# A change to a kernel

A Trainium2 kernel in Tile for eight cores. Each change is traced through the code before it is run; then its result is given, and at the end why.

## The inputs

From the reference program:

~~~python
D_MODEL = 2048
BATCH = 1
SEQ = 256
DEPTH = 1
CHUNK = 64
HEAD_DIM = 64
A_Q_HEADS = D_MODEL // 2 // HEAD_DIM
A_KV_HEADS = A_Q_HEADS // 8
A_GROUP = A_Q_HEADS // A_KV_HEADS
A_WINDOW = 128
A_WINDOW_CHUNKS = A_WINDOW // CHUNK
B_HEADS = D_MODEL // 2 // HEAD_DIM
B_LEFT_CHUNKS = 8
B_REL_CLIP = 256
T5_BUCKETS = 32
T5_MAX_DIST = 128
D_FF = -(-8 * D_MODEL // (3 * 256)) * 256
A_QW = A_Q_HEADS * HEAD_DIM
A_KVW = A_KV_HEADS * HEAD_DIM
B_W = B_HEADS * HEAD_DIM
IN_COLS = A_QW + 2 * A_KVW + 3 * B_W + 2 * D_MODEL
EPS = 1e-6
NEG = -1e30
kernel_name = 'hybrid_swa_sink_chunk_relbias_block'
_drawn_inputs = setup_float32
def setup_float32(seed: int = 0) -> dict:
    key = jax.random.key(0)
    ks = jax.random.split(key, 17)
    def nrm(k, shape, scale):
        return jax.random.normal(k, shape, jnp.float32) * scale
    return {
        'x': nrm(ks[0], (BATCH, SEQ, D_MODEL), 1.0),
        'norm_mix_g': 1.0 + nrm(ks[1], (DEPTH, D_MODEL), 0.02),
        'w_in': nrm(ks[2], (DEPTH, D_MODEL, IN_COLS), D_MODEL ** -0.5),
        'q_norm_a': 1.0 + nrm(ks[3], (DEPTH, HEAD_DIM), 0.02),
        'k_norm_a': 1.0 + nrm(ks[4], (DEPTH, HEAD_DIM), 0.02),
        'sink_a': nrm(ks[5], (DEPTH, A_Q_HEADS), 1.0),
        't5_bias': nrm(ks[6], (T5_BUCKETS, A_Q_HEADS), 0.3),
        'q_norm_b': 1.0 + nrm(ks[7], (DEPTH, HEAD_DIM), 0.02),
        'k_norm_b': 1.0 + nrm(ks[8], (DEPTH, HEAD_DIM), 0.02),
        'rel_bias_b': nrm(ks[9], (DEPTH, B_HEADS, 2 * B_REL_CLIP + 1), 0.3),
        'w_branch_a': nrm(ks[10], (DEPTH, A_QW, D_MODEL), A_QW ** -0.5),
        'w_branch_b': nrm(ks[11], (DEPTH, B_W, D_MODEL), B_W ** -0.5),
        'w_out': nrm(ks[12], (DEPTH, D_MODEL, D_MODEL), D_MODEL ** -0.5),
        'norm_ffn_g': 1.0 + nrm(ks[13], (DEPTH, D_MODEL), 0.02),
        'w_ffn_gate': nrm(ks[14], (DEPTH, D_MODEL, D_FF), D_MODEL ** -0.5),
        'w_ffn_up': nrm(ks[15], (DEPTH, D_MODEL, D_FF), D_MODEL ** -0.5),
        'w_ffn_down': nrm(ks[16], (DEPTH, D_FF, D_MODEL), D_FF ** -0.5),
    }
def setup_float32(seed=0):
    import zlib
    import numpy as np
    out = dict(_drawn_inputs(seed))
    spreads = {}
    factors = {'norm_mix_g': 8.0,
     'q_norm_a': 8.0,
     'k_norm_a': 8.0,
     'sink_a': 8.0,
     'q_norm_b': 8.0,
     'k_norm_b': 8.0,
     'norm_ffn_g': 3.788}
    for name, (base, spread) in spreads.items():
        noise = np.random.default_rng([zlib.crc32(name.encode()), seed]).standard_normal(out[name].shape)
        drawn = base * np.exp(spread * noise) if base else spread * noise
        out[name] = __import__('jax').numpy.asarray(drawn.astype(out[name].dtype))
    for name, factor in factors.items():
        out[name] = (out[name] * factor).astype(out[name].dtype)
    return out
def setup_inputs():
    return {k: jnp.asarray(v).astype(jnp.bfloat16) for k, v in setup_float32(0).items()}
~~~

## The kernel

This version passes the check below.

~~~python
import ml_dtypes
import numpy as np
import concourse.bass as bass
from concourse import mybir
AX = ("core_a", "core_b", "hbm")
BF = mybir.dt.bfloat16
F16 = mybir.dt.float16
F32 = mybir.dt.float32
I32 = mybir.dt.int32
ALU = mybir.AluOpType
ACT = mybir.ActivationFunctionType
XY = mybir.AxisListType
ET = mybir.EngineType
EPS = 1e-6
NEG = -1e30
def input_shard_spec():
    return {
        "w_branch_a": (None, None, AX),
        "w_branch_b": (None, None, AX),
        "w_out": (None, None, AX),
        "w_ffn_gate": (None, None, AX),
        "w_ffn_up": (None, None, AX),
        "w_ffn_down": (None, None, AX),
        "norm_ffn_g": (None, AX),
    }
def _bucket_onehot():
    rel = np.arange(-256, 128)
    nb, max_exact = 16, 8
    ret = (rel > 0).astype(np.int32) * nb
    n = np.abs(rel)
    large = max_exact + (
        np.log(np.maximum(n, 1) / max_exact) / np.log(128 / max_exact) * (nb - max_exact)
    ).astype(np.int32)
    large = np.minimum(large, nb - 1)
    b = ret + np.where(n < max_exact, n, large)
    return (b[None, :] == np.arange(32)[:, None]).astype(ml_dtypes.bfloat16)
def _masks():
    m = np.zeros((2, 128, 256), np.float32)
    m[0, :64, 192:] = NEG
    m[1, :64, 192:] = NEG
    m[1, :64, :64] = NEG
    m[1, 64:, :128] = NEG
    return m[:, ::-1].astype(ml_dtypes.bfloat16)
def kernel(tc, ins, outs):
    nc = tc.nc
    PE, DVE, AC, PL, SP = nc.tensor, nc.vector, nc.scalar, nc.gpsimd, nc.sync
    G = [list(range(8))]
    out = outs[0]
    eye = np.eye(128, dtype=np.float32)
    c_ident = nc.inline_tensor(
        np.concatenate([eye, eye[::-1]], 1).astype(ml_dtypes.bfloat16), name="c_ident"
    )
    c_onehot = nc.inline_tensor(_bucket_onehot(), name="c_onehot")
    c_masks = nc.inline_tensor(_masks(), name="c_masks")
    fl = np.zeros((8, 2), np.float32)
    fl[:4, 0] = 1.0
    fl[4:, 1] = 1.0
    c_flags = nc.inline_tensor(fl, name="c_flags")
    e_dram = nc.dram_tensor("e_dram", [4, 384], BF)
    def ids(e):
        pid = e.partition_id()
        a = pid // 4
        g = pid % 4
        return pid, a, g
    def within(v, lo, hi):
        return nc.s_assert_within(
            v, lo, hi,
            skip_runtime_bounds_check_because="one of the two terms is always zero: pid // 4 is 0 or 1",
        )
    sp_pid, sp_a, sp_g = ids(SP)
    offq = 1280 + sp_g * 256 - sp_a * 1280
    offk = (1 - sp_a) * (1280 + sp_g * 256) + 1024
    offv = (1 - sp_a) * (2304 + sp_g * 256) + 1024
    dv_pid, dv_a, dv_g = ids(DVE)
    win = ins["w_in"][0].rearrange("(k p) n -> p k n", p=128)
    x = ins["x"][0].rearrange("(t p) d -> p t d", p=128)
    sb = tc.sbuf_pool(name="sb", bufs=1)
    tmp = tc.sbuf_pool(name="tmp", bufs=2)
    ps = tc.psum_pool(name="ps", bufs=1)
    with sb as sb, tmp as tmp, ps as ps, tc.manual_schedule(engines={ET.PE, ET.SP, ET.DVE, ET.Activation}):
        def bank(tag="acc", dt=F32, shape=None, bufs=None):
            return ps.tile(
                shape or [128, 512], dt, tag=tag, name=tag,
                bufs=bufs or {"acc": 4, "tp": 2, "pd": 2}[tag],
            )
        oT_all = sb.tile([128, 8, 2, 256], BF, name="oT_all")
        mT_all = sb.tile([128, 8, 2, 256], BF, name="mT_all")
        hT_all = sb.tile([128, 8, 2, 256], BF, name="hT_all")
        ss_all = sb.tile([128, 8, 2], F32, name="ss_all")
        act_all = sb.tile([128, 5, 8, 256], BF, name="act_all")
        acth_all = sb.tile([128, 9, 256], BF, name="acth_all")
        out_all = sb.tile([128, 2, 8, 256], BF, name="out_all")
        shared = [oT_all, mT_all, hT_all, ss_all, act_all, acth_all, out_all]
        zt = sb.tile([128, 256], BF, name="zt")
        DVE.memset(zt[:], 0.0)
        wz = bank()
        for i in range(18):
            PE.matmul(wz[:, 0:256], zt[:, 0:128], zt[:], start=True, stop=True)
        onesb = sb.tile([128, 1], BF, name="onesb")
        DVE.memset(onesb[:], 1.0)
        onesf = sb.tile([128, 128], F32, name="onesf")
        DVE.memset(onesf[:], 1.0)
        warm = sb.tile([128, 1], F32, name="warm")
        DVE.memset(warm[:], 0.0)
        ident2 = sb.tile([128, 256], BF, name="ident2")
        AC.dma_start(out=ident2[:], in_=c_ident[:, :])
        ident = ident2[:, 0:128]
        flip = ident2[:, 128:256]
        par = sb.tile([16, 128], BF, name="par")
        AC.dma_start(out=par[:], in_=ins["norm_mix_g"][0].rearrange("(k p) -> k p", p=128))
        oneh = sb.tile([32, 384], BF, name="oneh")
        AC.dma_start(out=oneh[:], in_=c_onehot[:, :])
        AC.activation(warm[:], warm[:], ACT.Exp)
        xs = sb.tile([128, 2, 2048], BF, name="xs", tag="xs")
        for j in range(4):
            SP.dma_start(
                out=xs[:, :, j * 512 : (j + 1) * 512], in_=x[:, :, j * 512 : (j + 1) * 512]
            )
        wqkv = sb.tile([128, 3, 16, 256], BF, name="wqkv", tag="wqkv")
        def load_sec(s, off, k, n=4):
            return SP.dma_start(
                out=wqkv[:, s, k : k + n, :], in_=win[:, k : k + n, bass.ds(off, 256)]
            )
        load_sec(0, offk, 0)
        load_sec(0, offk, 4)
        flags = sb.tile([128, 2], F32, name="flags")
        SP.dma_start(
            out=flags[:], in_=c_flags[bass.ds(sp_pid, 1), :].partition_broadcast(128)
        )
        t5s = sb.tile([32, 4], BF, name="t5s")
        SP.dma_start(out=t5s[:], in_=ins["t5_bias"][:, bass.ds(sp_g * 4, 4)])
        load_sec(0, offk, 8)
        rbs = sb.tile([4, 384], BF, name="rbs")
        SP.dma_start(out=rbs[:], in_=ins["rel_bias_b"][0, bass.ds(sp_g * 4, 4), 0:384])
        load_sec(0, offk, 12)
        load_sec(1, offq, 0)
        load_sec(1, offq, 4)
        par2 = sb.tile([6, 128], BF, name="par2")
        for i, n in enumerate(("q_norm_a", "k_norm_a", "q_norm_b", "k_norm_b")):
            src = ins[n][0:1, :]
            dup = bass.AP(src.tensor, src.offset, [[64, 1], [0, 2], [1, 64]])
            PL.dma_start(
                out=par2[2 + i : 3 + i, :].rearrange("o (r d) -> o r d", r=2), in_=dup
            )
        PL.dma_start(out=par2[0:2, :], in_=ins["norm_ffn_g"][0].rearrange("(k p) -> k p", p=128))
        hds, kos, vos = [], [], []
        for j in range(4):
            hds.append(DVE.snap(within((1 - dv_a) * j + dv_a * (dv_g // 2), 0, 3)))
            kos.append(DVE.snap(within((1 - dv_a) * (64 * j) + dv_a * (dv_g // 2) * 64, 0, 192)))
            vos.append(
                DVE.snap(within((1 - dv_a) * (64 * j) + dv_a * (128 + (dv_g // 2) * 64), 0, 192))
            )
        touch = sb.tile([128, 8], BF, name="touch")
        DVE.tensor_copy(touch[:], zt[:, bass.ds(kos[0], 8)])
        tp = bank("tp", BF, [128, 1024])
        PE.transpose(tp[:, 0:16], par[:, :], ident[0:16, 0:16])
        prm = sb.tile([128, 16], F32, name="prm")
        DVE.tensor_copy(prm[:], tp[:, 0:16])
        xT = sb.tile([128, 16, 256], F16, name="xT")
        ssx = sb.tile([128, 2, 4], F32, name="ssx")
        prmb = prm[:].rearrange("p (k o) -> p k o", o=1)
        for q in range(8):
            tp = bank(("tp", "pd", "acc", "tp")[q % 4], BF, [128, 1024])
            for i in range(2):
                k = 2 * q + i
                for t in range(2):
                    PE.transpose(
                        tp[:, i * 256 + t * 128 : i * 256 + t * 128 + 128],
                        xs[:, t, k * 128 : (k + 1) * 128], ident,
                    )
            if q % 2 == 0:
                DVE.tensor_tensor(
                    xT[:, 2 * q : 2 * q + 2, :],
                    tp[:, 0:512].rearrange("p (k r) -> p k r", k=2),
                    prmb[:, 2 * q : 2 * q + 2, :].to_broadcast([128, 2, 256]), ALU.mult,
                )
            else:
                for i in range(2):
                    k = 2 * q + i
                    AC.activation(
                        xT[:, k, :], tp[:, i * 256 : (i + 1) * 256], ACT.Copy, scale=prm[:, k : k + 1]
                    )
        def squares():
            for j in range(4):
                for t in range(2):
                    junk = tmp.tile([128, 512], BF, name="junk", tag="junk%d" % t)
                    xj = xs[:, t, j * 512 : (j + 1) * 512]
                    if t == 0:
                        AC.activation(junk[:], xj, ACT.Square, accum_out=ssx[:, t, j : j + 1])
                    else:
                        DVE.scalar_tensor_tensor(
                            junk[:], xj, 1.0, xj, ALU.mult, ALU.mult, accum_out=ssx[:, t, j : j + 1]
                        )
        def rsqrt(dst, z, n):
            y = dst
            DVE.tensor_scalar(
                y.bitcast(I32), z.bitcast(I32), -0.5, float(0x5F3759DF), ALU.mult, ALU.add
            )
            for _ in range(2):
                a = tmp.tile([128, n], F32, name="nwt", tag="nwt%d" % n)
                DVE.tensor_mul(a[:], y, y)
                DVE.scalar_tensor_tensor(a[:], a[:], -0.5, z, ALU.mult, ALU.mult)
                DVE.scalar_tensor_tensor(y, a[:], 1.5, y, ALU.add, ALU.mult)
        def sect(s):
            p = bank()
            def part(k0, k1):
                for k in range(k0, k1):
                    for t in range(2):
                        PE.matmul(
                            p[:, t * 256 : (t + 1) * 256], xT[:, k, t * 128 : (t + 1) * 128],
                            wqkv[:, s, k, :], start=(k == 0 and t == 0), stop=(k == 15),
                            skip_group_check=True,
                        )
            return p, part
        def rnorm(p, nm):
            sq = tmp.tile([128, 512], BF, name="sq")
            AC.activation(sq[:], p[:], ACT.Square)
            ssq = sb.tile([128, 2, 4], F32, name="ssq" + nm)
            DVE.reduce_sum(ssq[:], sq[:].rearrange("p (t h d) -> p t h d", t=2, h=4), XY.X)
            z = sb.tile([128, 2, 4], F32, name="z" + nm)
            DVE.scalar_tensor_tensor(
                z[:], ssq[:], 1.0 / 64,
                epsx[:].rearrange("p (t o) -> p t o", o=1).to_broadcast([128, 2, 4]),
                ALU.mult, ALU.add,
            )
            r = sb.tile([128, 2, 4], F32, name="r" + nm)
            rsqrt(r[:].rearrange("p t h -> p (t h)"), z[:].rearrange("p t h -> p (t h)"), 8)
            return r
        def transposed(src, nm, gain):
            tp = bank("tp", F16, [128, 1024])
            for c in range(2):
                for t in range(2):
                    PE.transpose(
                        tp[:, c * 256 + t * 128 : c * 256 + (t + 1) * 128],
                        src[:, t, c * 128 : (c + 1) * 128], identh[:],
                    )
            o = sb.tile([128, 2, 256], F16, name=nm)
            v = tp[:, 0:512].rearrange("p (c r) -> p c r", c=2)
            if gain is None:
                DVE.tensor_copy(o[:], v)
            else:
                DVE.tensor_scalar(o[:], v, gain, None, ALU.mult)
            return o
        pk, kpart = sect(0)
        kpart(0, 8)
        t5f = sb.tile([32, 4], BF, name="t5f")
        DVE.tensor_scalar(t5f[:], t5s[:], flags[0:32, 1:2], None, ALU.mult)
        selb = sb.tile([4, 4], BF, name="selb")
        DVE.tensor_scalar(selb[:], ident[0:4, 0:4], flags[0:4, 0:1], None, ALU.mult)
        ep = bank()
        PE.matmul(ep[0:4, 0:384], t5f[:], oneh[:], start=True, stop=False)
        PE.matmul(ep[0:4, 0:384], selb[:], rbs[:], start=False, stop=True)
        es = sb.tile([4, 384], BF, name="es")
        DVE.tensor_copy(es[:], ep[0:4, 0:384])
        squares()
        SP.dma_start(out=e_dram[:, :], in_=es[:])
        load_sec(1, offq, 8)
        load_sec(1, offq, 12)
        maskt = sb.tile([128, 256], BF, name="maskt")
        SP.dma_start(
            out=maskt[:],
            in_=c_masks[bass.ds(sp_a, 1), :, :].rearrange("o p c -> (o p) c"),
        )
        sinkb = sb.tile([128, 4], BF, name="sinkb")
        SP.dma_start(
            out=sinkb[:], in_=ins["sink_a"][0:1, bass.ds(sp_g * 4, 4)].partition_broadcast(128)
        )
        load_sec(2, offv, 0)
        ub = sb.tile([128, 4, 257], BF, name="ub")
        SP.dma_start(
            out=ub[:, :, 0:256], in_=bass.AP(e_dram, 1, [[1, 128], [384, 4], [1, 256]])
        )
        for k in range(4, 16, 4):
            load_sec(2, offv, k)
        wg = sb.tile([128, 2, 16, 256], BF, name="wg", tag="wg")
        for s in range(2):
            off = 4352 + 2048 * s + sp_pid * 256
            for k in range(0, 16, 8):
                SP.dma_start(out=wg[:, s, k : k + 8, :], in_=win[:, k : k + 8, bass.ds(off, 256)])
        xres = sb.tile([128, 2, 256], BF, name="xres")
        SP.dma_start(out=xres[:], in_=x[:, :, bass.ds(sp_pid * 256, 256)])
        wbr = sb.tile([128, 16, 256], BF, name="wbr")
        for i, n in enumerate(("w_branch_b", "w_branch_a")):
            SP.dma_start(
                out=wbr[:, i * 8 : i * 8 + 8, :],
                in_=ins[n][0].rearrange("(k p) n -> p k n", p=128),
            )
        tp = bank("tp", BF, [128, 1024])
        PE.transpose(tp[:, 0:6], par2[:, :], ident[0:6, 0:6])
        prm2 = sb.tile([128, 6], F32, name="prm2")
        DVE.tensor_copy(prm2[:], tp[:, 0:6])
        kpart(8, 16)
        identh = sb.tile([128, 128], F16, name="identh")
        DVE.tensor_copy(identh[:], ident)
        msx = sb.tile([128, 2], F32, name="msx")
        DVE.reduce_sum(msx[:], ssx[:], XY.X)
        zx = sb.tile([128, 2], F32, name="zx")
        DVE.tensor_scalar(zx[:], msx[:], 1.0 / 2048, EPS, ALU.mult, ALU.add)
        epsx = sb.tile([128, 2], F32, name="epsx")
        DVE.tensor_scalar(epsx[:], zx[:], EPS, None, ALU.mult)
        gq = sb.tile([128, 4], F32, name="gq")
        DVE.scalar_tensor_tensor(gq[:, 0:1], prm2[:, 2:3], 0.125, prm2[:, 3:4], ALU.mult, ALU.mult)
        DVE.scalar_tensor_tensor(gq[:, 1:2], prm2[:, 4:5], 0.125, prm2[:, 5:6], ALU.mult, ALU.mult)
        DVE.tensor_mul(gq[:, 2:3], gq[:, 0:1], flags[:, 1:2])
        DVE.scalar_tensor_tensor(
            gq[:, 3:4], gq[:, 1:2], flags[:, 0:1], gq[:, 2:3], ALU.mult, ALU.add
        )
        gf = sb.tile([128, 2], F32, name="gf")
        DVE.tensor_scalar(gf[:], prm2[:, 0:2], 0.5, None, ALU.mult)
        twoI = sb.tile([128, 128], BF, name="twoI")
        DVE.tensor_scalar(twoI[:], ident, 2.0, None, ALU.mult)
        pq, qpart = sect(1)
        rk = rnorm(pk, "k")
        ksel = sb.tile([128, 2, 4, 64], F16, name="ksel")
        pkv = pk[:].rearrange("p (t n) -> p t n", t=2)
        for j in range(4):
            DVE.tensor_tensor(
                ksel[:, :, j, :], pkv[:, :, bass.ds(kos[j], 64)],
                rk[:, :, bass.ds(hds[j], 1)].to_broadcast([128, 2, 64]), ALU.mult,
            )
        qpart(0, 16)
        rx = sb.tile([128, 2], F32, name="rx")
        rsqrt(rx[:], zx[:], 2)
        dg = sb.tile([128, 2, 128], F32, name="dg")
        for t in range(2):
            DVE.tensor_scalar(dg[:, t, :], ident, rx[:, t : t + 1], None, ALU.mult)
        for j in range(4):
            PL.tensor_tensor(ub[:, j, 0:256], ub[:, j, 0:256], maskt[:], ALU.add)
        negb = sb.tile([128, 1], F32, name="negb")
        DVE.tensor_scalar(negb[:], flags[:, 0:1], NEG, None, ALU.mult)
        DVE.tensor_scalar(
            ub[:, :, 256:257].rearrange("p j o -> p (j o)"), sinkb[:], flags[:, 1:2], negb[:, 0:1],
            ALU.mult, ALU.add,
        )
        pv, vpart = sect(2)
        vpart(0, 2)
        kT = transposed(ksel[:].rearrange("p t h d -> p t (h d)"), "kT", None)
        rq = rnorm(pq, "q")
        qn = sb.tile([128, 8, 64], F16, name="qn")
        DVE.tensor_tensor(
            qn[:], pq[:].rearrange("p (a d) -> p a d", d=64),
            rq[:].rearrange("p t (h o) -> p (t h) o", o=1).to_broadcast([128, 8, 64]), ALU.mult,
        )
        vpart(2, 11)
        psS = []
        for j in range(4):
            p = bank("acc" if j < 2 else "pd")
            PE.matmul(p[:, 0:129], flip, ub[:, j, 128:257], start=True, stop=False, skip_group_check=True)
            PE.matmul(p[:, 129:386], flip, ub[:, j, :], start=False, stop=False, skip_group_check=True)
            psS.append(p)
            if j == 1:
                vpart(11, 13)
        qT = transposed(qn[:].rearrange("p (t h) d -> p t (h d)", t=2), "qT", gq[:, 3:4])
        vpart(13, 16)
        for j in range(4):
            p = psS[j]
            b0, c = (j % 2) * 64, j // 2
            q_, k_ = qT[b0 : b0 + 64, c, :], kT[b0 : b0 + 64, c, :]
            PE.matmul(p[:, 0:128], q_[:, 0:128], k_[:, 0:128], start=False, stop=True, skip_group_check=True)
            PE.matmul(p[:, 129:385], q_[:, 128:256], k_, start=False, stop=True, skip_group_check=True)
        P, ls = [], []
        vn = sb.tile([128, 2, 256], BF, name="vn")
        for t in range(2):
            AC.activation(
                vn[:, t, :], pv[:, t * 256 : (t + 1) * 256], ACT.Copy, scale=rx[:, t : t + 1]
            )
        def soft1(j):
            p = psS[j]
            nm = tmp.tile([128, 2], F32, name="nm", bufs=4)
            DVE.reduce_max(nm[:, 1:2], p[:, 129:386], XY.X)
            DVE.reduce_max(nm[:, 0:1], p[:, 0:129], XY.X)
            DVE.tensor_scalar(nm[:], nm[:], -1.0, None, ALU.mult)
            pt = sb.tile([128, 386], BF, name="P%d" % j)
            l = tmp.tile([128, 2], F32, name="l", bufs=4)
            AC.activation(pt[:, 0:129], p[:, 0:129], ACT.Exp, bias=nm[:, 0:1], accum_out=l[:, 0:1])
            AC.activation(pt[:, 129:386], p[:, 129:386], ACT.Exp, bias=nm[:, 1:2], accum_out=l[:, 1:2])
            P.append(pt)
            ls.append(l)
        def soft2(j):
            pt, l = P[j], ls[j]
            ri = tmp.tile([128, 2], F32, name="ri", bufs=4)
            DVE.reciprocal(ri[:], l[:])
            DVE.tensor_scalar(pt[:, 0:128], pt[:, 0:128], ri[:, 0:1], None, ALU.mult)
            DVE.tensor_scalar(pt[:, 129:385], pt[:, 129:385], ri[:, 1:2], None, ALU.mult)
        vsel = sb.tile([128, 2, 4, 64], BF, name="vsel")
        th = sb.tile([128, 2, 2, 256], F32, name="th", tag="th")
        Rx = sb.tile([128, 256], F32, name="Rx")
        def gate(s, m):
            p = bank()
            def part(k0, k1):
                for k in range(k0, k1):
                    PE.matmul(
                        p[:, 0:256], wg[:, s, k, m * 128 : (m + 1) * 128], xT[:, k, :],
                        start=(k == 0), stop=(k == 15),
                    )
            def fin():
                DVE.tensor_tensor(th[:, s, m, :], p[:, 0:256], Rx[:], ALU.mult)
                AC.activation(th[:, s, m, :], th[:, s, m, :], ACT.Tanh, scale=0.5)
            return part, fin
        PT = []
        def ptrans(j):
            tp = bank("tp", BF, [128, 1024])
            for i, o in enumerate((0, 129, 257)):
                PE.transpose(tp[:, i * 128 : (i + 1) * 128], P[j][:, o : o + 128], ident)
            o = sb.tile([128, 384], BF, name="PT%d" % j)
            DVE.tensor_copy(o[:], tp[:, 0:384])
            PT.append(o)
        oT = sb.tile([128, 2, 256], BF, name="oT")
        def attnv(c):
            po = bank()
            for jj in range(2):
                j = 2 * c + jj
                o_ = po[jj * 64 : jj * 64 + 64, :]
                PE.matmul(o_[:, 0:128], vsel[:, 0, j, :], PT[j][:, 0:128], start=True, stop=True)
                PE.matmul(o_[:, 128:256], vsel[:, 0, j, :], PT[j][:, 128:256], start=True, stop=False)
                PE.matmul(o_[:, 128:256], vsel[:, 1, j, :], PT[j][:, 256:384], start=False, stop=True)
            return DVE.tensor_copy(oT[:, c, :], po[:, 0:256])
        cc_cm = tc.collective(
            replica_groups=G, shared_outs=[t[:] for t in shared], sems=20
        )
        with cc_cm as cc:
            nsem = [0]
            def bcast(dst, src, pat):
                s = cc.sems[nsem[0]]
                nsem[0] += 1
                n = cc.remote_dma_broadcast_einops(dst, src, remote_sem=s, repeat=pat)
                cc.wait_inc(s, n, acquire=[dst])
            g00, f00 = gate(0, 0)
            soft1(0)
            soft1(1)
            g00(0, 8)
            pr = bank()
            for t in range(2):
                PE.matmul(pr[:, t * 128 : (t + 1) * 128], onesf[:], dg[:, t, :], start=True, stop=True)
            DVE.tensor_copy(Rx[:], pr[:, 0:256])
            g00(8, 16)
            soft2(0)
            soft1(2)
            for j in range(4):
                DVE.tensor_copy(vsel[:, :, j, :], vn[:, :, bass.ds(vos[j], 64)])
            ptrans(0)
            soft2(1)
            soft1(3)
            g10, f10 = gate(1, 0)
            g10(0, 6)
            ptrans(1)
            soft2(2)
            g10(6, 10)
            attnv(0)
            bcast(oT_all[:, :, 0, :], oT[:, 0, :], "R p r -> S p R r")
            f00()
            g10(10, 16)
            ptrans(2)
            soft2(3)
            g01, f01 = gate(0, 1)
            g01(0, 6)
            ptrans(3)
            g01(6, 9)
            o_done = attnv(1)
            bcast(oT_all[:, :, 1, :], oT[:, 1, :], "R p r -> S p R r")
            f10()
            g01(9, 16)
            f01()
            g11, f11 = gate(1, 1)
            g11(0, 16)
            f11()
            def after(dma, inst):
                tc.add_manual_dep(
                    dma.ins, inst.ins.name,
                    mybir.DependencyInfo(mybir.DependencyClass.Sync, mybir.DependencyReason.DATA),
                    reason="exchange goes into the DMA queues before the later weights",
                )
            wo = sb.tile([128, 16, 256], BF, name="wo", tag="xs")
            wor = ins["w_out"][0].rearrange("(k p) n -> p k n", p=128)
            gr = ins["w_ffn_gate"][0].rearrange("(k p) n -> p k n", p=128)
            ur = ins["w_ffn_up"][0].rearrange("(k p) n -> p k n", p=128)
            for k in range(0, 16, 8):
                SP.dma_start(out=wo[:, k : k + 8, :], in_=wor[:, k : k + 8, :])
            wgt0 = sb.tile([128, 16, 256], BF, name="wgt0")
            wmid = sb.tile([128, 16, 768], BF, name="wmid")
            wup1 = sb.tile([128, 16, 384], BF, name="wup1", tag="wg")
            def load_wgt0(k):
                return SP.dma_start(out=wgt0[:, k : k + 4, :], in_=gr[:, k : k + 4, 0:256])
            after(load_wgt0(0), o_done)
            mT = sb.tile([128, 2, 256], BF, name="mT")
            for m in range(2):
                pb, pa = bank(), bank()
                def br(p, lo, c, first, last):
                    for i in range(4):
                        PE.matmul(
                            p[:, 0:256], wbr[:, (lo + i) * 2 + c, m * 128 : (m + 1) * 128],
                            oT_all[:, lo + i, c, :], start=(first and i == 0), stop=(last and i == 3),
                        )
                br(pb, 0, 0, True, False)
                br(pa, 4, 0, True, False)
                br(pa, 4, 1, False, True)
                br(pb, 0, 1, False, True)
                tb = tmp.tile([128, 256], F32, name="tb")
                ta = tmp.tile([128, 256], F32, name="ta")
                DVE.scalar_tensor_tensor(ta[:], th[:, 0, m, :], 1.0, pa[:, 0:256], ALU.add, ALU.mult)
                DVE.scalar_tensor_tensor(tb[:], th[:, 1, m, :], 1.0, pb[:, 0:256], ALU.add, ALU.mult)
                m_done = DVE.tensor_add(mT[:, m, :], ta[:], tb[:])
                bcast(mT_all[:, :, m, :], mT[:, m, :], "R p r -> S p R r")
                if m == 0:
                    after(load_wgt0(4), m_done)
                else:
                    after(load_wgt0(8), m_done)
                    load_wgt0(12)
            hg = sb.tile([128, 2, 256], BF, name="hg")
            hhi = sb.tile([128, 2, 256], BF, name="hhi")
            hlo = sb.tile([128, 2, 256], BF, name="hlo")
            sqh = sb.tile([128, 2, 256], BF, name="sqh")
            ph = [bank(), bank()]
            for m in range(2):
                for t in range(2):
                    PE.matmul(
                        ph[m][:, t * 128 : (t + 1) * 128], xres[:, t, m * 128 : (m + 1) * 128], twoI[:],
                        start=(t == 0), stop=False, skip_group_check=True,
                    )
            for half in range(2):
                for m in range(2):
                    for c in range(8):
                        PE.matmul(
                            ph[m][:, 0:256], wo[:, c * 2 + half, m * 128 : (m + 1) * 128],
                            mT_all[:, c, half, :], start=False, stop=(half == 1 and c == 7),
                            skip_group_check=True,
                        )
            for m in range(2):
                h_done = DVE.tensor_scalar(
                    hg[:, m, :], ph[m][:, 0:256], gf[:, m : m + 1], None, ALU.mult
                )
                bcast(hT_all[:, :, m, :], hg[:, m, :], "R p r -> S p R r")
                AC.activation(sqh[:, m, :], ph[m][:, 0:256], ACT.Square, scale=0.5)
                AC.copy(hhi[:, m, :], ph[m][:, 0:256])
            pss = bank()
            for t in range(2):
                for m in range(2):
                    PE.matmul(
                        pss[:, t : t + 1], sqh[:, m, t * 128 : (t + 1) * 128], onesb[:, 0:1],
                        start=(m == 0), stop=(m == 1),
                    )
            ssl = sb.tile([128, 2], F32, name="ssl")
            DVE.tensor_copy(ssl[:], pss[:, 0:2])
            bcast(ss_all[:], ssl[:], "R p t -> S p R t")
            for m in range(2):
                DVE.tensor_sub(hlo[:, m, :], ph[m][:, 0:256], hhi[:, m, :])
            for k in range(0, 16, 4):
                d = SP.dma_start(out=wmid[:, k : k + 4, 320:768], in_=gr[:, k : k + 4, 256:704])
                if k == 0:
                    after(d, h_done)
            for k in range(0, 16, 4):
                SP.dma_start(out=wmid[:, k : k + 4, 0:320], in_=ur[:, k : k + 4, 0:320])
            for k in range(0, 16, 4):
                SP.dma_start(out=wup1[:, k : k + 4, :], in_=ur[:, k : k + 4, 320:704])
            pds = []
            for t in range(2):
                pd = bank("pd")
                pds.append(pd)
                for m in range(2):
                    for i, h_ in enumerate((hhi, hlo)):
                        PE.matmul(
                            pd[:, m * 128 : (m + 1) * 128], h_[:, m, t * 128 : (t + 1) * 128], ident,
                            start=(i == 0 and m == 0), stop=False, skip_group_check=True,
                        )
            wd = sb.tile([128, 44, 256], BF, name="wd", tag="wqkv")
            wdf = ins["w_ffn_down"][0].rearrange("(c r) n -> c r n", r=704)
            def load_wd(part):
                if part == 0:
                    for c in range(8):
                        SP.dma_start(
                            out=wd[:, c * 5 : c * 5 + 2, :],
                            in_=wdf[c, 0:256].rearrange("(i p) n -> p i n", p=128),
                        )
                    for par_ in range(2):
                        SP.dma_start(
                            out=wd[par_ * 64 : par_ * 64 + 64, 40:44, :],
                            in_=ins["w_ffn_down"][0].rearrange("(s q r) n -> q r s n", q=2, r=704)[
                                par_, 256:320
                            ],
                        )
                else:
                    for c in range(8):
                        SP.dma_start(
                            out=wd[:, c * 5 + 2 : c * 5 + 5, :],
                            in_=wdf[c, 320:704].rearrange("(i p) n -> p i n", p=128),
                        )
            zh = sb.tile([128, 2], F32, name="zh")
            ssh = sb.tile([128, 2], F32, name="ssh")
            DVE.reduce_sum(ssh[:], ss_all[:].rearrange("p r t -> p t r"), XY.X)
            DVE.tensor_scalar(zh[:], ssh[:], 1.0 / 2048, EPS, ALU.mult, ALU.add)
            rh = sb.tile([128, 2], F32, name="rh")
            rsqrt(rh[:], zh[:], 2)
            Rh = sb.tile([128, 256], F32, name="Rh")
            dh = sb.tile([128, 2, 128], F32, name="dh")
            for t in range(2):
                DVE.tensor_scalar(dh[:, t, :], ident, rh[:, t : t + 1], None, ALU.mult)
            def proj(jobs, order):
                ps_, n = [j_[0] for j_ in jobs], len(order)
                cnt = 0
                for grp in order:
                    for p, w, c0 in jobs:
                        for i, (c, half) in enumerate(grp):
                            PE.matmul(
                                p[:, 0:256], w[:, c * 2 + half, c0 : c0 + 128], hT_all[:, c, half, :],
                                start=(cnt == 0 and i == 0), stop=(cnt == n - 1 and i == len(grp) - 1),
                            )
                    cnt += 1
            by_half = [[(c, h) for c in range(8)] for h in range(2)]
            by_chunk = [[(c, h) for c in (2 * q, 2 * q + 1) for h in range(2)] for q in range(4)]
            whole = [[(c, h) for h in range(2) for c in range(8)]]
            def silu(p, nm, lo=0):
                a = tmp.tile([128, 256], F32, name="pg")
                t_ = tg[:, nm, :]
                DVE.tensor_tensor(a[lo:], p[lo:, 0:256], Rh[lo:], ALU.mult)
                AC.activation(t_[lo:], a[lo:], ACT.Tanh, scale=0.5)
                PL.tensor_tensor(a[lo:], a[lo:], Rh[lo:], ALU.mult)
                DVE.scalar_tensor_tensor(t_[lo:], t_[lo:], 1.0, a[lo:], ALU.add, ALU.mult)
                return t_
            tg = sb.tile([128, 6, 256], F32, name="tg", tag="th")
            def finish_act(m, a, pu_):
                at = sb.tile([128, 256], BF, name="act%d" % m)
                d = DVE.tensor_tensor(at[:], pu_[:, 0:256], a, ALU.mult)
                bcast(act_all[:, m, :, :], at[:], "R p r -> S p R r")
                return d
            pg0, pg1 = bank(), bank()
            proj([(pg0, wgt0, 0), (pg1, wgt0, 128)], by_half)
            prh = bank()
            for t in range(2):
                PE.matmul(
                    prh[:, t * 128 : (t + 1) * 128], onesf[:], dh[:, t, :], start=True, stop=True
                )
            DVE.tensor_copy(Rh[:], prh[:, 0:256])
            a0, a1 = silu(pg0, 0), silu(pg1, 1)
            pg2, pg3, pg4 = bank(), bank(), bank()
            proj([(pg2, wmid, 384), (pg3, wmid, 512), (pg4, wmid, 640)], by_chunk)
            a2, a3, a4 = silu(pg2, 2), silu(pg3, 3), silu(pg4, 4)
            pu0, pu1, px = bank(), bank(), bank()
            proj([(pu0, wmid, 0), (pu1, wmid, 128), (px, wmid, 256)], by_chunk)
            finish_act(0, a0, pu0)
            finish_act(1, a1, pu1)
            load_wd(0)
            ax = silu(px, 5, 64)
            ath = sb.tile([64, 256], BF, name="acth")
            DVE.tensor_tensor(ath[:], px[0:64, 0:256], ax[64:128], ALU.mult)
            bcast(acth_all[0:64, 1:9, :], ath[:], "R p r -> S p R r")
            bcast(acth_all[64:128, 0:8, :], ath[:], "R p r -> S p R r")
            load_wd(1)
            for m, a in ((2, a2), (3, a3), (4, a4)):
                pu_ = bank()
                proj([(pu_, wup1, (m - 2) * 128)], whole)
                finish_act(m, a, pu_)
            for t in range(2):
                pd = pds[t]
                ra = slice(t * 128, (t + 1) * 128)
                seq = [(act_all[:, i, c, ra], c * 5 + i) for i in range(2) for c in range(8)]
                seq += [(acth_all[:, 1 + 2 * s, ra], 40 + s) for s in range(4)]
                seq += [(act_all[:, i, c, ra], c * 5 + i) for i in range(2, 5) for c in range(8)]
                for n, (l_, w_) in enumerate(seq):
                    PE.matmul(
                        pd[:, 0:256], l_, wd[:, w_, :], start=False, stop=(n == 43), skip_group_check=True
                    )
                ot = sb.tile([128, 256], BF, name="ot%d" % t)
                AC.activation(ot[:], pd[:, 0:256], ACT.Copy, scale=0.5)
                step = 128 if t == 0 else 32
                for r0 in range(0, 128, step):
                    rr = slice(r0, r0 + step)
                    bcast(out_all[rr, t, :, :], ot[rr, :], "R p n -> S p R n")
                for r0 in range(0, 128, step):
                    rr = slice(r0, r0 + step)
                    (AC if t == 1 and (r0 // step) % 2 else SP).dma_start(
                        out=out[0, t * 128 + r0 : t * 128 + r0 + step, :],
                        in_=out_all[rr, t, :, :].rearrange("p r n -> p (r n)"),
                    )
~~~

## The check

Each version is built for the chip and then run in the instruction-level simulator with its race detector on. The run must end, and the outputs must be finite and agree with the reference within bounds. A version can fail by a data race, a semaphore race, a deadlock, NaN or inf, wrong values, a read of memory that it has not written, or a refusal by the build. The simulator fills memory that was never written with NaN and refuses most reads of bytes that still belong to an earlier tile. Tile gives a tile its slot at its first write; tiles of one tag take their slots in the order in which the code first writes them, while other ready work may be reordered; a deadlock over slots is found when the kernel is built.

## Change 1, to the kernel above

~~~diff
--- before.py
+++ after.py
@@ -72,6 +72,7 @@
     offk = (1 - sp_a) * (1280 + sp_g * 256) + 1024
     offv = (1 - sp_a) * (2304 + sp_g * 256) + 1024
     dv_pid, dv_a, dv_g = ids(DVE)
+    pe_pid, pe_a, pe_g = ids(PE)
     win = ins["w_in"][0].rearrange("(k p) n -> p k n", p=128)
     x = ins["x"][0].rearrange("(t p) d -> p t d", p=128)
     sb = tc.sbuf_pool(name="sb", bufs=1)
@@ -94,8 +95,13 @@
         zt = sb.tile([128, 256], BF, name="zt")
         DVE.memset(zt[:], 0.0)
         wz = bank()
-        for i in range(18):
+        for i in range(13):
             PE.matmul(wz[:, 0:256], zt[:, 0:128], zt[:], start=True, stop=True)
+        vos = [
+            PE.snap(within((1 - pe_a) * (64 * j) + pe_a * (128 + (pe_g // 2) * 64), 0, 192))
+            for j in range(4)
+        ]
+        PE.matmul(wz[0:64, 0:64], zt[:, bass.ds(vos[0], 64)], zt[:, 0:64], start=True, stop=True)
         onesb = sb.tile([128, 1], BF, name="onesb")
         DVE.memset(onesb[:], 1.0)
         onesf = sb.tile([128, 128], F32, name="onesf")
@@ -143,13 +149,10 @@
                 out=par2[2 + i : 3 + i, :].rearrange("o (r d) -> o r d", r=2), in_=dup
             )
         PL.dma_start(out=par2[0:2, :], in_=ins["norm_ffn_g"][0].rearrange("(k p) -> k p", p=128))
-        hds, kos, vos = [], [], []
+        hds, kos = [], []
         for j in range(4):
             hds.append(DVE.snap(within((1 - dv_a) * j + dv_a * (dv_g // 2), 0, 3)))
             kos.append(DVE.snap(within((1 - dv_a) * (64 * j) + dv_a * (dv_g // 2) * 64, 0, 192)))
-            vos.append(
-                DVE.snap(within((1 - dv_a) * (64 * j) + dv_a * (128 + (dv_g // 2) * 64), 0, 192))
-            )
         touch = sb.tile([128, 8], BF, name="touch")
         DVE.tensor_copy(touch[:], zt[:, bass.ds(kos[0], 8)])
         tp = bank("tp", BF, [128, 1024])
@@ -243,16 +246,16 @@
             return o
         pk, kpart = sect(0)
         kpart(0, 8)
+        squares()
         t5f = sb.tile([32, 4], BF, name="t5f")
-        DVE.tensor_scalar(t5f[:], t5s[:], flags[0:32, 1:2], None, ALU.mult)
+        PL.tensor_scalar(t5f[:], t5s[:], flags[0:32, 1:2], None, ALU.mult)
         selb = sb.tile([4, 4], BF, name="selb")
-        DVE.tensor_scalar(selb[:], ident[0:4, 0:4], flags[0:4, 0:1], None, ALU.mult)
+        PL.tensor_scalar(selb[:], ident[0:4, 0:4], flags[0:4, 0:1], None, ALU.mult)
         ep = bank()
         PE.matmul(ep[0:4, 0:384], t5f[:], oneh[:], start=True, stop=False)
         PE.matmul(ep[0:4, 0:384], selb[:], rbs[:], start=False, stop=True)
         es = sb.tile([4, 384], BF, name="es")
         DVE.tensor_copy(es[:], ep[0:4, 0:384])
-        squares()
         SP.dma_start(out=e_dram[:, :], in_=es[:])
         load_sec(1, offq, 8)
         load_sec(1, offq, 12)
@@ -291,7 +294,7 @@
         DVE.tensor_copy(prm2[:], tp[:, 0:6])
         kpart(8, 16)
         identh = sb.tile([128, 128], F16, name="identh")
-        DVE.tensor_copy(identh[:], ident)
+        PL.tensor_copy(identh[:], ident)
         msx = sb.tile([128, 2], F32, name="msx")
         DVE.reduce_sum(msx[:], ssx[:], XY.X)
         zx = sb.tile([128, 2], F32, name="zx")
@@ -299,16 +302,24 @@
         epsx = sb.tile([128, 2], F32, name="epsx")
         DVE.tensor_scalar(epsx[:], zx[:], EPS, None, ALU.mult)
         gq = sb.tile([128, 4], F32, name="gq")
-        DVE.scalar_tensor_tensor(gq[:, 0:1], prm2[:, 2:3], 0.125, prm2[:, 3:4], ALU.mult, ALU.mult)
-        DVE.scalar_tensor_tensor(gq[:, 1:2], prm2[:, 4:5], 0.125, prm2[:, 5:6], ALU.mult, ALU.mult)
-        DVE.tensor_mul(gq[:, 2:3], gq[:, 0:1], flags[:, 1:2])
-        DVE.scalar_tensor_tensor(
+        PL.scalar_tensor_tensor(gq[:, 0:1], prm2[:, 2:3], 0.125, prm2[:, 3:4], ALU.mult, ALU.mult)
+        PL.scalar_tensor_tensor(gq[:, 1:2], prm2[:, 4:5], 0.125, prm2[:, 5:6], ALU.mult, ALU.mult)
+        PL.tensor_tensor(gq[:, 2:3], gq[:, 0:1], flags[:, 1:2], ALU.mult)
+        PL.scalar_tensor_tensor(
             gq[:, 3:4], gq[:, 1:2], flags[:, 0:1], gq[:, 2:3], ALU.mult, ALU.add
         )
         gf = sb.tile([128, 2], F32, name="gf")
-        DVE.tensor_scalar(gf[:], prm2[:, 0:2], 0.5, None, ALU.mult)
+        PL.tensor_scalar(gf[:], prm2[:, 0:2], 0.5, None, ALU.mult)
         twoI = sb.tile([128, 128], BF, name="twoI")
-        DVE.tensor_scalar(twoI[:], ident, 2.0, None, ALU.mult)
+        PL.tensor_scalar(twoI[:], ident, 2.0, None, ALU.mult)
+        negb = sb.tile([128, 1], F32, name="negb")
+        PL.tensor_scalar(negb[:], flags[:, 0:1], NEG, None, ALU.mult)
+        PL.tensor_scalar(
+            ub[:, :, 256:257].rearrange("p j o -> p (j o)"), sinkb[:], flags[:, 1:2], negb[:, 0:1],
+            ALU.mult, ALU.add,
+        )
+        for j in range(4):
+            PL.tensor_tensor(ub[:, j, 0:256], ub[:, j, 0:256], maskt[:], ALU.add)
         pq, qpart = sect(1)
         rk = rnorm(pk, "k")
         ksel = sb.tile([128, 2, 4, 64], F16, name="ksel")
@@ -319,19 +330,6 @@
                 rk[:, :, bass.ds(hds[j], 1)].to_broadcast([128, 2, 64]), ALU.mult,
             )
         qpart(0, 16)
-        rx = sb.tile([128, 2], F32, name="rx")
-        rsqrt(rx[:], zx[:], 2)
-        dg = sb.tile([128, 2, 128], F32, name="dg")
-        for t in range(2):
-            DVE.tensor_scalar(dg[:, t, :], ident, rx[:, t : t + 1], None, ALU.mult)
-        for j in range(4):
-            PL.tensor_tensor(ub[:, j, 0:256], ub[:, j, 0:256], maskt[:], ALU.add)
-        negb = sb.tile([128, 1], F32, name="negb")
-        DVE.tensor_scalar(negb[:], flags[:, 0:1], NEG, None, ALU.mult)
-        DVE.tensor_scalar(
-            ub[:, :, 256:257].rearrange("p j o -> p (j o)"), sinkb[:], flags[:, 1:2], negb[:, 0:1],
-            ALU.mult, ALU.add,
-        )
         pv, vpart = sect(2)
         vpart(0, 2)
         kT = transposed(ksel[:].rearrange("p t h d -> p t (h d)"), "kT", None)
@@ -341,6 +339,11 @@
             qn[:], pq[:].rearrange("p (a d) -> p a d", d=64),
             rq[:].rearrange("p t (h o) -> p (t h) o", o=1).to_broadcast([128, 8, 64]), ALU.mult,
         )
+        rx = sb.tile([128, 2], F32, name="rx")
+        rsqrt(rx[:], zx[:], 2)
+        dg = sb.tile([128, 2, 128], F32, name="dg")
+        for t in range(2):
+            PL.tensor_scalar(dg[:, t, :], ident, rx[:, t : t + 1], None, ALU.mult)
         vpart(2, 11)
         psS = []
         for j in range(4):
@@ -382,7 +385,6 @@
             DVE.reciprocal(ri[:], l[:])
             DVE.tensor_scalar(pt[:, 0:128], pt[:, 0:128], ri[:, 0:1], None, ALU.mult)
             DVE.tensor_scalar(pt[:, 129:385], pt[:, 129:385], ri[:, 1:2], None, ALU.mult)
-        vsel = sb.tile([128, 2, 4, 64], BF, name="vsel")
         th = sb.tile([128, 2, 2, 256], F32, name="th", tag="th")
         Rx = sb.tile([128, 256], F32, name="Rx")
         def gate(s, m):
@@ -411,9 +413,9 @@
             for jj in range(2):
                 j = 2 * c + jj
                 o_ = po[jj * 64 : jj * 64 + 64, :]
-                PE.matmul(o_[:, 0:128], vsel[:, 0, j, :], PT[j][:, 0:128], start=True, stop=True)
-                PE.matmul(o_[:, 128:256], vsel[:, 0, j, :], PT[j][:, 128:256], start=True, stop=False)
-                PE.matmul(o_[:, 128:256], vsel[:, 1, j, :], PT[j][:, 256:384], start=False, stop=True)
+                PE.matmul(o_[:, 0:128], vn[:, 0, bass.ds(vos[j], 64)], PT[j][:, 0:128], start=True, stop=True)
+                PE.matmul(o_[:, 128:256], vn[:, 0, bass.ds(vos[j], 64)], PT[j][:, 128:256], start=True, stop=False)
+                PE.matmul(o_[:, 128:256], vn[:, 1, bass.ds(vos[j], 64)], PT[j][:, 256:384], start=False, stop=True)
             return DVE.tensor_copy(oT[:, c, :], po[:, 0:256])
         cc_cm = tc.collective(
             replica_groups=G, shared_outs=[t[:] for t in shared], sems=20
@@ -426,43 +428,38 @@
                 n = cc.remote_dma_broadcast_einops(dst, src, remote_sem=s, repeat=pat)
                 cc.wait_inc(s, n, acquire=[dst])
             g00, f00 = gate(0, 0)
-            soft1(0)
-            soft1(1)
-            g00(0, 8)
+            g10, f10 = gate(1, 0)
+            for j in range(4):
+                soft1(j)
+            g00(0, 16)
             pr = bank()
             for t in range(2):
                 PE.matmul(pr[:, t * 128 : (t + 1) * 128], onesf[:], dg[:, t, :], start=True, stop=True)
-            DVE.tensor_copy(Rx[:], pr[:, 0:256])
-            g00(8, 16)
+            AC.copy(Rx[:], pr[:, 0:256])
+            g10(0, 16)
             soft2(0)
-            soft1(2)
-            for j in range(4):
-                DVE.tensor_copy(vsel[:, :, j, :], vn[:, :, bass.ds(vos[j], 64)])
+            soft2(1)
+            g01, f01 = gate(0, 1)
+            g01(0, 8)
             ptrans(0)
-            soft2(1)
-            soft1(3)
-            g10, f10 = gate(1, 0)
-            g10(0, 6)
+            soft2(2)
+            g01(8, 12)
             ptrans(1)
-            soft2(2)
-            g10(6, 10)
+            soft2(3)
+            g01(12, 14)
             attnv(0)
             bcast(oT_all[:, :, 0, :], oT[:, 0, :], "R p r -> S p R r")
-            f00()
-            g10(10, 16)
             ptrans(2)
-            soft2(3)
-            g01, f01 = gate(0, 1)
-            g01(0, 6)
+            g01(14, 16)
             ptrans(3)
-            g01(6, 9)
+            g11, f11 = gate(1, 1)
+            g11(0, 3)
             o_done = attnv(1)
             bcast(oT_all[:, :, 1, :], oT[:, 1, :], "R p r -> S p R r")
+            f00()
             f10()
-            g01(9, 16)
             f01()
-            g11, f11 = gate(1, 1)
-            g11(0, 16)
+            g11(3, 16)
             f11()
             def after(dma, inst):
                 tc.add_manual_dep(
@@ -482,49 +479,51 @@
             def load_wgt0(k):
                 return SP.dma_start(out=wgt0[:, k : k + 4, :], in_=gr[:, k : k + 4, 0:256])
             after(load_wgt0(0), o_done)
+            for k in range(4, 16, 4):
+                load_wgt0(k)
             mT = sb.tile([128, 2, 256], BF, name="mT")
+            pba = [(bank(), bank()) for m in range(2)]
+            def br(m, which, lo, c, first, last):
+                for i in range(4):
+                    PE.matmul(
+                        pba[m][which][:, 0:256], wbr[:, (lo + i) * 2 + c, m * 128 : (m + 1) * 128],
+                        oT_all[:, lo + i, c, :], start=(first and i == 0), stop=(last and i == 3),
+                    )
             for m in range(2):
-                pb, pa = bank(), bank()
-                def br(p, lo, c, first, last):
-                    for i in range(4):
-                        PE.matmul(
-                            p[:, 0:256], wbr[:, (lo + i) * 2 + c, m * 128 : (m + 1) * 128],
-                            oT_all[:, lo + i, c, :], start=(first and i == 0), stop=(last and i == 3),
-                        )
-                br(pb, 0, 0, True, False)
-                br(pa, 4, 0, True, False)
-                br(pa, 4, 1, False, True)
-                br(pb, 0, 1, False, True)
+                br(m, 0, 0, 0, True, False)
+                br(m, 1, 4, 0, True, False)
+            for m in range(2):
+                br(m, 1, 4, 1, False, True)
+                br(m, 0, 0, 1, False, True)
+                pb, pa = pba[m]
                 tb = tmp.tile([128, 256], F32, name="tb")
                 ta = tmp.tile([128, 256], F32, name="ta")
                 DVE.scalar_tensor_tensor(ta[:], th[:, 0, m, :], 1.0, pa[:, 0:256], ALU.add, ALU.mult)
                 DVE.scalar_tensor_tensor(tb[:], th[:, 1, m, :], 1.0, pb[:, 0:256], ALU.add, ALU.mult)
                 m_done = DVE.tensor_add(mT[:, m, :], ta[:], tb[:])
                 bcast(mT_all[:, :, m, :], mT[:, m, :], "R p r -> S p R r")
-                if m == 0:
-                    after(load_wgt0(4), m_done)
-                else:
-                    after(load_wgt0(8), m_done)
-                    load_wgt0(12)
+            def load_gb(k):
+                return SP.dma_start(out=wmid[:, k : k + 4, 320:768], in_=gr[:, k : k + 4, 256:704])
+            after(load_gb(0), m_done)
+            load_gb(4)
             hg = sb.tile([128, 2, 256], BF, name="hg")
             hhi = sb.tile([128, 2, 256], BF, name="hhi")
             hlo = sb.tile([128, 2, 256], BF, name="hlo")
             sqh = sb.tile([128, 2, 256], BF, name="sqh")
-            ph = [bank(), bank()]
+            ph = [bank("tp", F32, [128, 512]), bank("tp", F32, [128, 512])]
             for m in range(2):
                 for t in range(2):
                     PE.matmul(
                         ph[m][:, t * 128 : (t + 1) * 128], xres[:, t, m * 128 : (m + 1) * 128], twoI[:],
                         start=(t == 0), stop=False, skip_group_check=True,
                     )
-            for half in range(2):
-                for m in range(2):
-                    for c in range(8):
-                        PE.matmul(
-                            ph[m][:, 0:256], wo[:, c * 2 + half, m * 128 : (m + 1) * 128],
-                            mT_all[:, c, half, :], start=False, stop=(half == 1 and c == 7),
-                            skip_group_check=True,
-                        )
+            for m, half, cs in ((0, 0, range(8)), (1, 0, range(3)), (0, 1, range(8)), (1, 0, range(3, 8)), (1, 1, range(8))):
+                for c in cs:
+                    PE.matmul(
+                        ph[m][:, 0:256], wo[:, c * 2 + half, m * 128 : (m + 1) * 128],
+                        mT_all[:, c, half, :], start=False, stop=(half == 1 and c == 7),
+                        skip_group_check=True,
+                    )
             for m in range(2):
                 h_done = DVE.tensor_scalar(
                     hg[:, m, :], ph[m][:, 0:256], gf[:, m : m + 1], None, ALU.mult
@@ -544,10 +543,8 @@
             bcast(ss_all[:], ssl[:], "R p t -> S p R t")
             for m in range(2):
                 DVE.tensor_sub(hlo[:, m, :], ph[m][:, 0:256], hhi[:, m, :])
-            for k in range(0, 16, 4):
-                d = SP.dma_start(out=wmid[:, k : k + 4, 320:768], in_=gr[:, k : k + 4, 256:704])
-                if k == 0:
-                    after(d, h_done)
+            after(load_gb(8), h_done)
+            load_gb(12)
             for k in range(0, 16, 4):
                 SP.dma_start(out=wmid[:, k : k + 4, 0:320], in_=ur[:, k : k + 4, 0:320])
             for k in range(0, 16, 4):
@@ -634,7 +631,7 @@
             pg2, pg3, pg4 = bank(), bank(), bank()
             proj([(pg2, wmid, 384), (pg3, wmid, 512), (pg4, wmid, 640)], by_chunk)
             a2, a3, a4 = silu(pg2, 2), silu(pg3, 3), silu(pg4, 4)
-            pu0, pu1, px = bank(), bank(), bank()
+            pu0, pu1, px = bank("tp", F32, [128, 512]), bank("tp", F32, [128, 512]), bank()
             proj([(pu0, wmid, 0), (pu1, wmid, 128), (px, wmid, 256)], by_chunk)
             finish_act(0, a0, pu0)
             finish_act(1, a1, pu1)
~~~

### Trace

1. The diff in order, without judgement.
   - `ids(PE)`; warm-up loop 18 → 13; `vos` snapped on PE; one extra matmul into `wz[0:64, 0:64]`.
   - `hds`, `kos` stay on DVE; `vos` leaves DVE.
   - `squares()` moves before `t5f`; `t5f`, `selb`, `identh`, `gq`, `gf`, `twoI`, `negb`, `dg` and the `ub` sink column move to PL; the mask add moves earlier; `rx`/`dg` move after `qn`.
   - `vsel` is removed; `attnv` reads `vn[:, t, bass.ds(vos[j], 64)]`.
   - The gate, softmax and attention sequence is reordered (tag `acc`, tag `tp`); the `Rx` copy moves to AC.
   - `load_wgt0` and `load_gb` are reordered; `pba` takes four `acc` tiles up front.
   - `ph`, `pu0`, `pu1` move to tag `tp`; the `wo` loop is reordered.

2. Warm-up. `zt` is written whole by `DVE.memset(zt[:], 0.0)`. The slice `zt[:, vos[0]:vos[0]+64]` ends at most at 256, since `vos` is at most 192. With `pe_a` = 0 it gives 0, 64, 128, 192; with `pe_a` = 1 it gives 128 or 192. These equal the old DVE values. The operand is bf16 SBUF and the output PSUM, so this closes.

3. Does PL touch PSUM anywhere? The Trainium skill's PSUM page states that GpSimd cannot access it. `t5s`, `flags`, `ident`, `prm2`, `sinkb`, `ub`, `maskt`, `rx` are all SBUF tiles; `prm2` was copied out of `tp` by DVE. No PL operand is PSUM.

4. Writers before readers on PL. `gq[:, 2:3]` reads `gq[:, 0:1]`, and `gq[:, 3:4]` reads columns 1 and 2, all written just above. `negb` precedes its use. `ub` columns 0:256 come from the SP load and column 256 from the sink line, both before the `flip` matmuls. `rx` is written by DVE before `dg` and before the `vn` copies on AC. Tile sets these waits from the accesses, so program order suffices here.

5. `vn` replaces `vsel`. `vsel[:, t, j, :]` was a copy of `vn[:, t, vos[j]:vos[j]+64]`; the new stationary operand is that same slice, 128 partitions by 64 columns. The values are unchanged.

6. Now the `acc` slots. `bank` gives `{"acc": 4, "tp": 2, "pd": 2}`, eight banks in all. Each `gate` makes one `p = bank()`, released only after its last reader, the DVE line in `fin`: `DVE.tensor_tensor(th[:, s, m, :], p[:, 0:256], Rx[:], ALU.mult)`. The context line `tc.manual_schedule(engines={ET.PE, ET.SP, ET.DVE, ET.Activation})` names PE and DVE, so their code order matters.

7. State at the start of the collective block: `pk` and `ep` are finished; `pq` ends with `qn`; `pv` ends with the `vn` copies; `psS[0]` and `psS[1]` end with their `Exp` reads. `psS[2]`, `psS[3]` sit in `pd`.

8. First writes in the new order, by hand.
   - `g00(0, 16)`: the slot left by `pq`. Live gates: g00.
   - `pr`: the slot left by `pv`, freed by `AC.copy(Rx[:], pr[:, 0:256])`.
   - `g10(0, 16)`: a freed slot. Live: g00, g10.
   - `g01(0, 8)`: another. Live: g00, g10, g01.
   - `attnv(0)`: `po` takes the fourth slot, freed by the DVE copy into `oT[:, 0, :]`.
   - `g11(0, 3)`: takes that fourth slot. Live: g00, g10, g01, g11.
   - `attnv(1)`: `po = bank()` needs a fifth.

9. Does anything release a gate before `attnv(1)`? The calls `f00()`, `f10()`, `f01()` now stand after `o_done = attnv(1)` and its `bcast`. The old `f00()` after `attnv(0)` is removed. So no DVE reader of any gate bank precedes `attnv(1)` in the code. `g11` cannot be released either: its remaining matmuls `g11(3, 16)` and `f11()` come later still.

10. Can `f00()` run early on DVE? Ahead of it on DVE stands `return DVE.tensor_copy(oT[:, c, :], po[:, 0:256])` for c = 1, which reads the second `po`. That `po` is written by PE matmuls that wait for a slot. The slot waits for the g00 reader, which is behind the copy. The cycle is PE `attnv(1)` → slot of g00 → `f00` on DVE → `oT[:, 1]` copy → PE `attnv(1)`.

11. Does the earlier code show the same count? There, `f00()` came after `attnv(0)` and freed g00 before `g01` was written; at the second `po` the live gates were g10 and g01, so three slots were in use. `g11` started only after `f01()`. The old order held; the new one asks for five of four.

12. The remaining places. `pba` takes four `acc` slots after `f11()`, which fits by itself. `ph` on `tp` has two tiles of 512 fp32, one bank each; the `PT` copies free both slots first. `pss` needs one `acc` slot, with `pba` done. `pu0`, `pu1` on `tp` come after `ph` is last read by the `hlo` subtraction; `px` uses `acc`. `stop` in the `wo` loop falls on half 1, c = 7 for each m, and the (m, half, c) triples cover all 32 once.

13. `load_gb(0)` waits on `m_done`, `load_gb(8)` on `h_done`; all four cover k = 0 to 15 of `wmid[:, :, 320:768]`. `load_wgt0` covers 0, 4, 8, 12. Nothing is left unwritten.

14. Weighing: the data flow, the PL operands and the indices hold. The slot count at `attnv(1)` does not: four gate accumulators are all live, with every release behind the copy that needs the fifth. With PE and DVE kept in code order this is met on every schedule, and a slot deadlock is found at the build. The forecast is a deadlock.

Verdict before the run: it deadlocks (chance of passing: 4 in 100).

### Result

The version was refused by the build.

~~~text
ValueError: I-326: Engine Pool is invalid for TensorScalarPtr instruction. Must be DVE. A scalar_tensor_tensor runs only on the Vector engine (DVE), and the compiler refuses the program. Use nc.vector.scalar_tensor_tensor
~~~

## Trying a fix

Message I-326 says that a `scalar_tensor_tensor`, built as TensorScalarPtr, runs on DVE only and was given to Pool. The change moved three such calls to `PL`: the ones writing `gq[:, 0:1]`, `gq[:, 1:2]` and `gq[:, 3:4]`. No other printed call has this slip, so these three return to DVE, and the plain `PL.tensor_tensor` between them stays. The refusal hid the cycle of step 10. At `attnv(1)` four gate tiles, g00, g10, g01 and g11, hold all 4 `acc` slots, and `po` needs a fifth, while `f00()` stands behind the DVE copy that reads `po`. A repair must release one gate earlier. `f00()` after the first `oT` broadcast does this and keeps the early `g11(0, 3)`.

~~~diff
--- before.py
+++ after.py
@@ -303,8 +303,8 @@
         DVE.tensor_scalar(epsx[:], zx[:], EPS, None, ALU.mult)
         gq = sb.tile([128, 4], F32, name="gq")
-        PL.scalar_tensor_tensor(gq[:, 0:1], prm2[:, 2:3], 0.125, prm2[:, 3:4], ALU.mult, ALU.mult)
-        PL.scalar_tensor_tensor(gq[:, 1:2], prm2[:, 4:5], 0.125, prm2[:, 5:6], ALU.mult, ALU.mult)
+        DVE.scalar_tensor_tensor(gq[:, 0:1], prm2[:, 2:3], 0.125, prm2[:, 3:4], ALU.mult, ALU.mult)
+        DVE.scalar_tensor_tensor(gq[:, 1:2], prm2[:, 4:5], 0.125, prm2[:, 5:6], ALU.mult, ALU.mult)
         PL.tensor_tensor(gq[:, 2:3], gq[:, 0:1], flags[:, 1:2], ALU.mult)
-        PL.scalar_tensor_tensor(
+        DVE.scalar_tensor_tensor(
             gq[:, 3:4], gq[:, 1:2], flags[:, 0:1], gq[:, 2:3], ALU.mult, ALU.add
         )
@@ -450,4 +450,5 @@
             attnv(0)
             bcast(oT_all[:, :, 0, :], oT[:, 0, :], "R p r -> S p R r")
+            f00()
             ptrans(2)
             g01(14, 16)
@@ -457,5 +458,4 @@
             o_done = attnv(1)
             bcast(oT_all[:, :, 1, :], oT[:, 1, :], "R p r -> S p R r")
-            f00()
             f10()
             f01()
~~~

No `scalar_tensor_tensor` is left on Pool. Tile orders the DVE, Pool, DVE chain on `gq` by its accesses, without a cycle. With `f00()` ahead of the second `po`, the live `acc` tiles there are g10, g01, g11 and `po`, four of four; `pba` comes after all gates are read. The remaining risk is another refusal, of a Pool `tensor_scalar` with pointer scalars or of a PE operand at a register offset. That weighs less than the counts that close. Chance of passing: 80 in 100.

The patched version was refused by the build.

~~~text
AssertionError: matmul with a register-addressed operand needs every operand at partition 0; out starts at partition 64
~~~

### A second try, on top of the first

The first fault is gone, and another that it hid now shows. The message says that a matmul with a register-addressed operand needs every operand at partition 0, and that an output starts at partition 64. In `attnv` the change replaced `vsel[:, 0, j, :]` by `vn[:, 0, bass.ds(vos[j], 64)]`, with `vos` snapped on PE. For `jj` = 1, `o_ = po[jj * 64 : jj * 64 + 64, :]` starts at 64. The warm-up matmul starts at 0 and is legal. A repair has to keep each head's output at partition 0. `po` has 512 columns and uses 256, so head `jj` can take columns `jj * 256` onward; two DVE copies then place both heads in `oT`. Restoring `vsel` would undo the change's aim.

~~~diff
--- before.py
+++ after.py
@@ -413,9 +413,10 @@
             for jj in range(2):
                 j = 2 * c + jj
-                o_ = po[jj * 64 : jj * 64 + 64, :]
+                o_ = po[0:64, jj * 256 : (jj + 1) * 256]
                 PE.matmul(o_[:, 0:128], vn[:, 0, bass.ds(vos[j], 64)], PT[j][:, 0:128], start=True, stop=True)
                 PE.matmul(o_[:, 128:256], vn[:, 0, bass.ds(vos[j], 64)], PT[j][:, 128:256], start=True, stop=False)
                 PE.matmul(o_[:, 128:256], vn[:, 1, bass.ds(vos[j], 64)], PT[j][:, 256:384], start=False, stop=True)
-            return DVE.tensor_copy(oT[:, c, :], po[:, 0:256])
+            DVE.tensor_copy(oT[0:64, c, :], po[0:64, 0:256])
+            return DVE.tensor_copy(oT[64:128, c, :], po[0:64, 256:512])
         cc_cm = tc.collective(
             replica_groups=G, shared_outs=[t[:] for t in shared], sems=20
~~~

Every operand of the six matmuls per `attnv` call now starts at partition 0. The 512 fp32 columns fill one bank, and each group has stopped before the next `start=True` clears bits there, so finished data stays. The second copy moves partitions 0 to 63 onto 64 to 127, a shift like the one `ath` makes by reading `ax[64:128]`. The `acc` count is unchanged. A further refusal of the PE register slices, or a slot miscount, remains possible. Chance of passing: 80 in 100.

The patched version passed the check.

The run confirms that the patched version builds and passes; it was not run on a chip. The patch cures each refusal. It gives up the three `gq` products on Pool and `f00()` after the second exchange, and adds a DVE copy per `attnv` call. No run tested the `f00()` move alone. "A repair must release one gate earlier" is false: writing `g11(0, 3)` after `attnv(1)` also leaves four tiles. "Restoring `vsel` would undo the change's aim" overstates: that is one part of it. So "A repair has to keep each head's output at partition 0" is too strict: with `vsel` read at a fixed address, the odd head's output could stay at partition 64.

## Why change 1 failed

Two rules come from the messages of the builds: the first refused change 1, and the second refused the first patched version. A `scalar_tensor_tensor` belongs to the Vector engine; in the passing kernel the prefix `DVE.` on the `gq` products protected them. The message does not say which of the three calls it met; the first in code order is likely.

The second rule ties a register address to where the operands start: once one operand of a matmul has one, no operand may start off partition 0. Before the change, the DVE copy into `vsel` used the register, and the matmul read `vsel[:, 0, j, :]` at a fixed address. The output of the odd head could therefore stand in the upper half of `po`.

A third rule, by the trace's count, is that, on an engine kept in code order, a tile of a full tag waits for a release that must not stand behind its own reader on that engine. No run showed that deadlock.

On a chip. The build refuses this version, so no program exists and nothing reaches a chip.

The trace in hindsight. Step 3 is true in what it says, but it stopped short. It asked "Does PL touch PSUM anywhere?" and closed on memory alone, without asking whether each Vector method is also legal on `PL`. Step 4 quoted the `gq` columns only for data order. Step 14's claim that "the PL operands" hold repeats the gap, and its claim that "the indices hold" is false for the register slices of `vn` in the odd heads' matmuls.

Step 5 has the same shape: it shows that the values of `vn` and `vsel` are equal, but not that the matmul may read `vn` through a register while `o_` starts at `jj * 64`. The warm-up matmul of step 2 could not show this, since its output starts at partition 0.

The deadlock of steps 8 to 10 recounts correctly, but no run reported it: the failing version was refused for the engine first, and the first try had already moved `f00()`. The patched version does not have it, since g00 is read before the second `po` asks for a slot. The forecast of failure was right, while the kind that it named was not the one reported.

To carry over. When a change moves an instruction to another engine, or a register address into another instruction, check that the engine accepts that kind of instruction and where its operands may start, as well as the memory and the values: `scalar_tensor_tensor` is refused on Pool, and a matmul with a register-addressed operand needs every operand at partition 0.
